# A change to a kernel

A Trainium2 kernel in Tile for eight cores. Each change is traced through the code before it is run; then its result is given, and at the end why.

## The inputs

From the reference program:

~~~python
D_MODEL = 2048
BATCH = 1
SEQ = 256
DEPTH = 1
N_META = 16
GRID_W = 64
ROW_WIN = 8
COL_WIN = 16
NA_HEAD_DIM = 64
NA_WIDTH = D_MODEL // 2
NA_HEADS = NA_WIDTH // NA_HEAD_DIM
SSM_WIDTH = D_MODEL // 2
SSM_GROUP = 16
SSM_GROUPS = SSM_WIDTH // SSM_GROUP
SSM_STATE = 64
DT_MIN = 1e-3
DT_MAX = 1e-1
D_FF = ((8 * D_MODEL // 3 + 255) // 256) * 256
CONV_W = 3
RMS_EPS = 1e-6
IN_SPLITS = [NA_WIDTH, 2 * NA_WIDTH, 3 * NA_WIDTH, 3 * NA_WIDTH + SSM_WIDTH,
             3 * NA_WIDTH + SSM_WIDTH + D_MODEL]
IN_COLS = 3 * NA_WIDTH + SSM_WIDTH + 2 * D_MODEL
kernel_name = "hybrid_natten_s5_convffn_encoder"
~~~

The reference program's inputs, by name, type and shape, before any split over the cores:

~~~text
x: bfloat16 [1, 256, 2048]
meta_tokens: bfloat16 [16, 2048]
norm1_g: bfloat16 [1, 2048]
w_in: bfloat16 [1, 2048, 8192]
na_rpb: bfloat16 [1, 16, 15, 31]
ssm_lam_re: bfloat16 [1, 2, 64, 64]
ssm_lam_im: bfloat16 [1, 2, 64, 64]
ssm_log_step: bfloat16 [1, 2, 64]
ssm_b_re: bfloat16 [1, 2, 64, 64, 16]
ssm_b_im: bfloat16 [1, 2, 64, 64, 16]
ssm_c_re: bfloat16 [1, 2, 64, 16, 64]
ssm_c_im: bfloat16 [1, 2, 64, 16, 64]
ssm_d: bfloat16 [1, 1024]
w_glu: bfloat16 [1, 1024, 1024]
w_proj_na: bfloat16 [1, 1024, 2048]
w_proj_ssm: bfloat16 [1, 1024, 2048]
w_out: bfloat16 [1, 2048, 2048]
norm2_g: bfloat16 [1, 2048]
w_up: bfloat16 [1, 2048, 11264]
conv_w: bfloat16 [1, 3, 5632]
conv_b: bfloat16 [1, 5632]
w_down: bfloat16 [1, 5632, 2048]
final_g: bfloat16 [2048]
~~~

## The kernel

This version passes the check below. Parts that the changes do not touch are left out, as marked.

~~~python
import math
import concourse.bass as bass
import concourse.tile as tile
from concourse import mybir
BF = mybir.dt.bfloat16
F32 = mybir.dt.float32
ACT = mybir.ActivationFunctionType
ALU = mybir.AluOpType
AX = mybir.AxisListType
D = 2048
L = 272
NM = 16
FFC = 704
EPS = 1e-6
NEG = -1e30
TC = 8
NCH = L // TC
TOK = [(0, NM), (NM, 128), (NM + 128, 128)]
C0 = 14
M2 = L - C0
TOK2 = [(0, 2), (2, 128), (130, 128)]
NP = 17
def input_shard_spec():
    s8 = ("core_a", "core_b", "hbm")
    return {
# ... lines 26 to 44 left out
def kernel(tc: tile.TileContext, ins: dict, outs: list) -> None:
    nc = tc.nc
    V, S, G, T, SP = nc.vector, nc.scalar, nc.gpsimd, nc.tensor, nc.sync
    RG = [list(range(8))]
    out2 = outs[0].rearrange("b l d -> (b l) d")
    pid = SP.partition_id()
    with (
        tc.sbuf_pool(name="sb", bufs=1) as sb,
        tc.tile_pool(name="ps", bufs=4, space=bass.MemoryType.PSUM) as psp,
    ):
        def ps(shape, dt=F32, name="pt", tag="P"):
            return psp.tile(shape, dt, name=name, tag=tag)
        def tl(shape, dt, name, tag=None):
            return sb.tile(shape, dt, name=name, tag=tag or name)
        def after(dma, ins):
            tc.add_manual_dep(dma.ins, ins.ins.name,
                              mybir.DependencyInfo(mybir.DependencyClass.Sync, mybir.DependencyReason.DATA))
        yg = tl([128, 8, M2], BF, "yg")
        og = tl([128, 8, M2], BF, "og")
        zg = tl([128, 8, M2], BF, "zg")
        mg = [tl([128, 8, M2], BF, f"mg{i}") for i in range(2)]
        hg = [tl([128, 8, M2], BF, f"hg{i}") for i in range(2)]
        pg = tl([8, M2], F32, "pg")
        shared = [yg, og, zg, pg] + mg + hg
        with tc.collective(replica_groups=RG, shared_outs=[t[:] for t in shared], sems=len(shared)) as cc:
            slot = {id(t): s for t, s in zip(shared, cc.sems)}
            def gather(dst, src, pat):
                s = slot[id(dst)]
                inc = cc.remote_dma_broadcast_einops(dst[:], src, remote_sem=s, repeat=pat)
                cc.wait_inc(s, inc, acquire=[dst[:]])
            stp = tl([96, 2], BF, "stp")
            vecs = tl([96, 128], BF, "vecs")
            vecg = tl([32, 128], BF, "vecg")
            vecc = tl([96, 128], BF, "vecc")
            for t in (vecs, vecg, vecc):
                V.memset(t[:], 0.0)
            SP.dma_start(out=vecs[32:40, :], in_=ins["ssm_lam_re"][0].rearrange("d (p g) n -> (d p) (g n)", g=2))
            SP.dma_start(out=vecs[40:48, :], in_=ins["ssm_lam_im"][0].rearrange("d (p g) n -> (d p) (g n)", g=2))
            SP.dma_start(out=stp[64:72, :], in_=ins["ssm_log_step"][0].rearrange("d (p g) -> (d p) g", g=2))
            xm = tl([NM, D], BF, "xm")
            xh = [tl([128, 2, 1024], BF, f"xh{i}") for i in range(2)]
            SP.dma_start(out=xm[:], in_=ins["meta_tokens"][:, :])
            for hf in range(2):
                SP.dma_start(out=xh[hf][:], in_=ins["x"][0, :, hf * 1024:(hf + 1) * 1024]
                             .rearrange("(t p) c -> p t c", p=128))
            def xsrc(c, f):
                if c == 0:
                    return xm[:, f * 128:(f + 1) * 128]
                return xh[f // 8][:, c - 1, (f % 8) * 128:(f % 8 + 1) * 128]
            SP.dma_start(out=vecg[0:16, :], in_=ins["norm1_g"][0, :].rearrange("(t p) -> t p", p=128))
            braw = tl([128, 2, 8, 16], BF, "braw")
            craw = tl([128, 2, 2, 64], BF, "craw")
            for ri, nm in enumerate(["re", "im"]):
                G.dma_start(out=braw[:, ri], in_=bass.AP(ins["ssm_b_" + nm][:].tensor, 0, [[16, 128], [2048, 8], [1, 16]]))
            for ri, nm in enumerate(["re", "im"]):
                G.dma_start(out=craw[:, ri, :, :], in_=ins["ssm_c_" + nm][0].rearrange("d g c n -> (g c) d n"))
            idf = tl([128, 128], F32, "idf")
            idb = tl([128, 128], BF, "idb")
            idr = tl([128, 128], BF, "idr")
            wrm = tl([128, 128], BF, "wrm")
# ... lines 105 to 115 left out
            V.memset(onesf[:], 1.0)
            isd = 1.0 / math.sqrt(D)
            wps_ = ps([128, 128], F32, "warm", tag="S")
            for _ in range(36):
                T.matmul(wps_[:], wrm[:], wrm[:], start=True, stop=True)
            kti = tl([128, 2, 17 + NCH], F32, "kti")
            for d, lo, n, stp_, base in [(0, 0, 8, -1, 7), (1, 0, 8, 1, 0), (0, 8, 9, 1, 0), (1, 8, 9, -1, 8),
                                         (0, 17, NCH, TC, 0), (1, 17, NCH, -TC, TC * (NCH - 1))]:
                G.iota(kti[:, d, lo:lo + n], pattern=[[stp_, n]], base=base, channel_multiplier=0,
                       allow_small_or_imprecise_dtypes=True)
            fp = tl([128, 2, 8, 8, 2, 16], BF, "fp")
            gp = tl([128, 2, 8, 9, 2, 16], BF, "gp")
            kb = tl([128, 2, 9, 4, 32], BF, "kb")
            u4 = tl([128, 4, L], BF, "u4")
            sel = tl([128, 4, 224], BF, "sel")
            sd = tl([128, 2, 8, NCH + 2], BF, "sd")
            mi = tl([128, 4, 2, 16], F32, "mi")
            G.memset(fp[:].rearrange("s r a b c d -> s (r a b c d)").bitcast(F32), 0.0)
            G.memset(gp[:].rearrange("s r a b c d -> s (r a b c d)").bitcast(F32), 0.0)
            G.memset(mi[:], 0.0)
            G.memset(mi[:, :, 0, :], 1.0)
            G.memset(sel[:], 0.0)
            G.memset(kb[:].rearrange("s d k p c -> s (d k p c)").bitcast(F32), 0.0)
            G.memset(u4[:], 0.0)
# ... lines 140 to 142 left out
            wi = {}
            def load_win(n, idx, cuts):
                t = tl([128, 16, 128], BF, "wi_" + n, tag=f"w4_{idx}")
                m = 16 // cuts
                for c in range(cuts):
                    SP.dma_start(out=t[:, c * m:(c + 1) * m, :],
                                 in_=w_in[c * m * 128:(c + 1) * m * 128, bass.ds(col[n], 128)]
                                 .rearrange("(t p) n -> p t n", p=128))
                wi[n] = t
# ... lines 152 to 163 left out
            for j, (n, off) in enumerate([("gn", 4096), ("gs", 6144)]):
                for hlf in range(2):
                    t = tl([128, 8, 256], BF, f"wi_{n}{hlf}", tag=[["w4_4", "w4_5"], ["w4_0", "xm"]][j][hlf])
                    SP.dma_start(out=t[:], in_=w_in[hlf * 1024:(hlf + 1) * 1024, bass.ds(pid * 256 + off, 256)]
                                 .rearrange("(t p) n -> p t n", p=128))
                    gw[n, hlf] = t
            SP.dma_start(out=vecc[16:18, :], in_=ins["norm2_g"][0, :].rearrange("(t p) -> t p", p=128))
            SP.dma_start(out=vecc[18:19, :], in_=ins["ssm_d"][0:1, :])
            for i in range(4):
                src = ins["conv_w"][0, i, :] if i < 3 else ins["conv_b"][0, :]
                SP.dma_start(out=vecc[72 + 6 * i:77 + 6 * i, :], in_=src[0:640].rearrange("(t p) -> t p", p=128))
                SP.dma_start(out=vecc[77 + 6 * i:78 + 6 * i, 0:64], in_=src[640:704].rearrange("(t p) -> t p", p=64))
            wglu = tl([128, 8, 128], BF, "wglu")
            SP.dma_start(out=wglu[:], in_=ins["w_glu"][0].rearrange("(t p) n -> p t n", p=128))
            def rows_to_cols(vec, n, name):
                vps = ps([128, 96], BF, "vps", tag="S")
                T.transpose(vps[:, 0:n], vec[0:n, :], idb[0:n, 0:n])
                vf = tl([128, n], F32, name)
                V.tensor_copy(vf[:], vps[:, 0:n])
                return vf
            V.tensor_copy(vecs[64:72, :].rearrange("p (g n) -> p g n", g=2),
                          stp[64:72, :].unsqueeze(2).to_broadcast([8, 2, 64]))
            vfs = rows_to_cols(vecs, 96, "vfs")
            lre = vfs[:, 32:40]
            lim = vfs[:, 40:48]
            g1 = rows_to_cols(vecg, 32, "vfg")
            step = tl([128, 8], F32, "step")
            S.activation(out=step[:], in_=vfs[:, 64:72], func=ACT.Exp)
            ea = tl([128, 8], F32, "ea")
            th = tl([128, 8], F32, "th")
# ... lines 194 to 201 left out
            NQ = 17 + NCH
# ... lines 203 to 206 left out
            MAGIC = 12582912.0
            TWO_PI = 6.283185
# ... lines 209 to 224 left out
            snc, csc = trc
            xT = tl([128, 16, L], BF, "xT")
            hh = tl([128, 16, L], BF, "hh")
            hl = tl([128, 16, L], BF, "hl")
            sums = ps([128, L], F32, "sums")
            for b, f0 in enumerate(range(0, 16, 3)):
                fs = range(f0, min(16, f0 + 3))
                m = len(fs)
                xp = ps([128, 3, L], BF, "xp")
                for f in fs:
                    for c, (o, n) in enumerate(TOK):
                        T.transpose(xp[:, f - f0, o:o + n], xsrc(c, f), idb[0:n, 0:n])
                if b % 2:
                    V.tensor_copy(xT[:, f0:f0 + m, :], xp[:, 0:m, :])
                else:
                    S.copy(out=xT[:, f0:f0 + m, :], in_=xp[:, 0:m, :])
                for f in fs:
                    V.tensor_scalar(out=hh[:, f, :], in0=xT[:, f, :], scalar1=g1[:, f:f + 1],
                                    scalar2=None, op0=ALU.mult)
                sqx = tl([128, 3, L], BF, f"sqx{b}", tag=f"pb{b % 2}")
                V.tensor_tensor(out=sqx[:, 0:m], in0=xT[:, f0:f0 + m, :], in1=xT[:, f0:f0 + m, :], op=ALU.mult)
                for f in fs:
                    T.matmul(sums[:], onesb[:], sqx[:, f - f0], start=(f == 0), stop=(f == 15))
            r1b = tl([128, L], F32, "r1b")
            S.activation(out=r1b[:], in_=sums[:], func=ACT.Abs_reciprocal_sqrt, scale=1.0 / D, bias=epsc[:])
            def proj(w, rhss):
                p = ps([128, L])
                n = len(rhss) * 16
                i = 0
                for r in rhss:
                    for k in range(16):
                        T.matmul(p[:], w(k), r[:, k, :], start=(i == 0), stop=(i == n - 1))
                        i += 1
                return p
# ... lines 259 to 261 left out
            for p in range(4):
                for jj in range(4):
                    o_, i_ = u4[32 * jj:32 * jj + 32, p, 0:L - jj], u[32 * p:32 * p + 32, jj:L]
                    if jj == 3 and p < 3:
                        S.copy(out=o_, in_=i_)
                    else:
                        V.tensor_copy(o_, i_)
            magv = mag[:].rearrange("s d p k -> s (d p) k")
            pr = tl([128, 8, 17], F32, "pr")
# ... lines 271 to 312 left out
            V.tensor_tensor(out=bb[:, 1], in0=b2[:, 0], in1=b1[:, 1], op=ALU.subtract)
            def times_powers(dst, px, n, nm, re_terms, im_terms, peng):
                for ri, (x0, p0, x1, p1, op) in enumerate([re_terms, im_terms]):
                    ts = []
                    for q_, (x_, p_) in enumerate([(x0, p0), (x1, p1)]):
                        t = tl([128, 8, n, 16], BF, f"{nm}{ri}{q_}", tag=f"{nm}{q_}")
                        peng.tensor_tensor(out=t[:], in0=px[:, p_], in1=x_.unsqueeze(2).to_broadcast([128, 8, n, 16]), op=ALU.mult)
                        ts.append(t)
                    for g in range(2):
                        sl = slice(64 * g, 64 * g + 64)
                        V.tensor_tensor(out=dst[sl, ri, :, :, g, :], in0=ts[0][sl], in1=ts[1][sl], op=op)
            times_powers(fp, pxf, 8, "tf", (bb[:, 0], 0, bb[:, 1], 1, ALU.subtract), (bb[:, 0], 1, bb[:, 1], 0, ALU.add), V)
            cm = tl([128, 2, 2, 2, 64], BF, "cm")
            msk = tl([128, 2], F32, "msk")
            mt = tl([128, 128], F32, "mt")
            V.tensor_tensor(out=mt[:], in0=idf[:], in1=mi[:].rearrange("s a b c -> s (a b c)"), op=ALU.mult)
            V.tensor_reduce(out=msk[:, 0:1], in_=mt[:], axis=AX.X, op=ALU.add)
            V.tensor_scalar(out=msk[:, 1:2], in0=msk[:, 0:1], scalar1=-1.0, scalar2=1.0, op0=ALU.mult, op1=ALU.add)
            for g in range(2):
                V.tensor_scalar(out=cm[:, :, :, g, :], in0=craw[:], scalar1=msk[:, g:g + 1], scalar2=None, op0=ALU.mult)
            ct = tl([128, 2, 8, 16], BF, "ct")
            cps = ps([128, 4, 128], BF, "cps", tag="S")
# ... lines 335 to 344 left out
            for b8 in range(4):
                tp = ps([128, 8, 128], BF, "tp", tag="S")
                for i in range(8):
                    ix = b8 * 8 + i
                    ri, dp, j4 = ix // 16, (ix // 2) % 8, ix % 2
                    T.transpose(tp[:, i, :], fp[:, ri, dp, 4 * j4:4 * j4 + 4].rearrange("s j g c -> s (j g c)"), idb[:])
                S.copy(out=wxv[:, b8 * 8:b8 * 8 + 8, :], in_=tp[:])
            for jj in range(4):
                G.tensor_copy(sel[:, jj, 96:128], idb[:, 32 * jj:32 * jj + 32])
            u4v = u4[:].rearrange("s p (c j) -> s p c j", j=TC)
            xps = [ps([128, 8, NCH], F32, f"xs{ri}", tag="S") for ri in range(2)]
# ... lines 356 to 384 left out
            for d in range(2):
                kps = ps([128, 9, 32], F32, "kps", tag="S")
                for p in range(4):
                    dp = d * 4 + p
                    for ri in range(2):
                        T.matmul(kps[32 * p:32 * p + 32, :, :],
                                 fp[:, ri, dp, 7 if d == 0 else 0].rearrange("s g c -> s (g c)"),
                                 gp[:, ri, dp].rearrange("s k g c -> s k (g c)"),
                                 start=(ri == 0), stop=(ri == 1), tile_position=(0, 32 * p))
                for p in range(4):
                    S.copy(out=kb[32 * p:32 * p + 32, d, :, p, :], in_=kps[32 * p:32 * p + 32])
            vfc = rows_to_cols(vecc, 96, "vfc")
            g2 = vfc[:, 16:18]
            dgd = tl([128, 128], BF, "dgd")
            V.tensor_scalar(out=dgd[:], in0=idf[:], scalar1=vfc[:, 18:19], scalar2=None, op0=ALU.mult)
            def cw(i, t, n=128):
                return vfc[0:n, 72 + 6 * i + t:73 + 6 * i + t]
            yps = ps([128, NCH, TC], F32, "yps", tag="S")
            uv = u[:].rearrange("s (c j) -> s c j", j=TC)
            T.matmul(yps[:], dgd[:], uv, start=True, stop=False)
            for tau in range(8):
                for d in range(2):
# ... lines 407 to 431 left out
            y = tl([128, M2], BF, "y")
            S.activation(out=y[:], in_=yps[:].rearrange("s c j -> s (c j)")[:, C0:L], func=ACT.Gelu_apprx_tanh)
            gather(yg, y[:], "R p f -> S p R f")
            for f in range(16):
                V.scalar_tensor_tensor(out=hl[:, f, :], in0=xT[:, f, :], scalar=g1[:, f:f + 1],
                                       in1=hh[:, f, :], op0=ALU.mult, op1=ALU.subtract)
            r1t = tl([128, 3], F32, "r1t")
            rtp = ps([128, 4], F32, "rtp")
            for c, (o, n) in enumerate(TOK):
                T.matmul(rtp[0:n, c:c + 1], r1b[0:1, o:o + n], onesf[0:1, 0:1], start=True, stop=True)
            V.tensor_copy(r1t[0:NM, 0:1], rtp[0:NM, 0:1])
            V.tensor_copy(r1t[:, 1:3], rtp[:, 1:3])
# ... lines 444 to 465 left out
            xo = tl([128, 3, 256], BF, "xo")
            SP.dma_start(out=xo[0:2, 0, :], in_=ins["meta_tokens"][C0:NM, bass.ds(pid * 256, 256)])
            SP.dma_start(out=xo[:, 1:3, :], in_=ins["x"][0, :, bass.ds(pid * 256, 256)]
                         .rearrange("(t p) n -> p t n", p=128))
            gfb = tl([128, 256], BF, "gfb")
            SP.dma_start(out=gfb[:], in_=ins["final_g"][:].partition_broadcast(128))
            for r in range(2):
                v_ = bt[64 * r:64 * r + 64].rearrange("s h i c -> s (h i) c")
# ... lines 474 to 481 left out
            for h in range(2):
# ... lines 483 to 485 left out
                for qt in range(2):
                    i = h * 2 + qt
                    qs = slice(NM + 128 * qt, NM + 128 * qt + 128)
                    sp = ps([128, L], F32, "sp")
                    pb = tl([128, L], BF, f"pb_{i}", tag=f"pb{i % 2}")
                    T.matmul(sp[:], q[hs, qs], kk[hs, :], start=True, stop=False)
                    T.matmul(sp[:, NM:L], idr[:], bt[:, h, 2 - 2 * qt:6 - 2 * qt, :].rearrange("s i c -> s (i c)"),
                             start=False, stop=True)
                    V.tensor_reduce(out=mx[:, i:i + 1], in_=sp[:], axis=AX.X, op=ALU.max, negate=True)
# ... lines 495 to 523 left out
                T.matmul(op_[hs, 0:NM], vt[0:NM, 0, hs], pmt[:, 32 * h:32 * h + NM], start=True, stop=True)
            o = tl([128, M2], BF, "o")
            V.tensor_copy(o[:], op_[:, C0:L])
            gather(og, o[:], "R p f -> S p R f")
            def gate_mm(w):
                p = ps([128, M2])
                for k in range(16):
                    T.matmul(p[:], w(k), hh[:, k, C0:L], start=(k == 0), stop=(k == 15))
                return p
            sg = {}
            for n, sc in [("gn", 0.5), ("gs", 0.25)]:
                for i in range(2):
                    gps = gate_mm(lambda k: gw[n, k // 8][:, k % 8, i * 128:(i + 1) * 128])
                    gt = tl([128, M2], BF, f"gt{n}{i}")
                    V.tensor_tensor(out=gt[:], in0=gps[:], in1=r1b[:, C0:L], op=ALU.mult)
                    S.activation(out=gt[:], in_=gt[:], func=ACT.Tanh, scale=0.5)
                    V.tensor_scalar(out=gt[:], in0=gt[:], scalar1=sc, scalar2=sc, op0=ALU.mult, op1=ALU.add)
                    sg[n, i] = gt
            wua, wub = [], []
            w_up = ins["w_up"][0]
            for lst, w, lo, tags in [(wua, 384, 0, ["xT", "xh0", "xh1", "hl"]), (wub, 320, 384, ["fp", "gp", "wx", "hh"])]:
                for kq in range(4):
                    t = tl([128, 2, 4, w], BF, f"wu{w}_{kq}", tag=tags[kq])
                    for ah in range(2):
                        SP.dma_start(out=t[:, ah], in_=w_up[kq * 512:(kq + 1) * 512, bass.ds(pid * FFC + ah * 5632 + lo, w)]
                                     .rearrange("(t p) n -> p t n", p=128))
                    lst.append(t)
            def wup(k, ah, i):
                lst, c = (wua, i) if i < 3 else (wub, i - 3)
                return lst[k // 4][:, ah, k % 4, c * 128:(c + 1) * 128]
            wtl = tl([128, 16, 128], BF, "wtl", tag="xm")
            for kq in range(4):
                G.tensor_copy(wtl[:, 4 * kq:4 * kq + 4].rearrange("p t (a n) -> p a t n", a=2), wub[kq][:, :, :, 256:320])
            gl = ps([128, M2])
            for r in range(8):
                T.matmul(gl[:], wglu[:, r, :], yg[:, r, :], start=(r == 0), stop=(r == 7))
            tg_ = tl([128, M2], F32, "tglu")
            S.activation(out=tg_[:], in_=gl[:], func=ACT.Tanh, scale=0.5)
            z = tl([128, M2], BF, "z")
            V.scalar_tensor_tensor(out=z[:], in0=tg_[:], scalar=1.0, in1=y[:], op0=ALU.add, op1=ALU.mult)
            gather(zg, z[:], "R p f -> S p R f")
            mt_ = [tl([128, M2], F32, f"mt{i}") for i in range(2)]
            for i in range(2):
                yn = ps([128, M2])
                for r in range(8):
                    T.matmul(yn[:], wpn[:, r, i * 128:(i + 1) * 128], og[:, r, :], start=(r == 0), stop=(r == 7))
                V.tensor_tensor(out=mt_[i][:], in0=yn[:], in1=sg["gn", i][:], op=ALU.mult)
            mxs = tl([128, 2, M2], BF, "mxs")
            for i in range(2):
# ... lines 573 to 575 left out
                t = tl([128, M2], F32, f"mz{i}")
                V.tensor_tensor(out=t[:], in0=yz[:], in1=sg["gs", i][:], op=ALU.mult)
                V.tensor_tensor(out=mxs[:, i, :], in0=t[:], in1=mt_[i][:], op=ALU.add)
                gather(mg[i], mxs[:, i, :], "R p f -> S p R f")
            wd = []
            wdv = ins["w_down"][0].rearrange("(r f) n -> f r n", f=FFC)
            for i in range(6):
                n = 128 if i < 5 else 64
                t = tl([n, 8, 256], BF, f"wd{i}", tag=["w4_1", "w4_2", "w4_3", "w4_0", "tf0", "tf1"][i])
                SP.dma_start(out=t[:], in_=wdv[i * 128:i * 128 + n, :, :])
                wd.append(t)
            h2 = tl([128, 2, M2], BF, "h2")
            hs_ = tl([128, 2, M2], BF, "hs")
            sq = tl([128, 2, M2], BF, "sq")
            hps = [ps([128, M2], F32, "hp") for _ in range(2)]
# ... lines 591 to 594 left out
            for j in range(2):
                for i in range(2):
# ... lines 597 to 601 left out
                    if j == 0:
                        continue
                    V.tensor_scalar(out=hs_[:, i, :], in0=hp[:], scalar1=g2[:, i:i + 1], scalar2=None, op0=ALU.mult)
                    gather(hg[i], hs_[:, i, :], "R p f -> S p R f")
                    S.activation(out=sq[:, i, :], in_=hp[:], func=ACT.Square, scale=isd)
                    S.copy(out=h2[:, i, :], in_=hp[:])
            pps = ps([1, M2], F32, "pps", tag="S")
            for i in range(2):
                T.matmul(pps[:], onesb[:, 0:1], sq[:, i, :], start=(i == 0), stop=(i == 1))
            psb = tl([1, M2], F32, "psb")
            V.tensor_copy(psb[:], pps[:])
            gather(pg, psb[:], "R p f -> S (R p) f")
            r2p = ps([128, M2], F32, "r2p", tag="S")
            T.matmul(r2p[:], onesf[:], pg[:], start=True, stop=True)
            r2b = tl([128, M2], F32, "r2b")
            S.activation(out=r2b[:], in_=r2p[:], func=ACT.Abs_reciprocal_sqrt, bias=epsc[:])
        FO = [0, 1, 2, 3, 5, 4]
        ag = [tl([128 if i < 5 else 64, 8, 256], BF, f"ag{i}", tag=["yg", "og", "zg", "mg0", "mg1", "kb"][i]) for i in range(6)]
        fg = [tl([128, 8, 258], BF, f"fg{i}", tag=["pxf", "pxg"][i]) for i in range(2)]
        shared = ag + fg
        with tc.collective(replica_groups=RG, shared_outs=[t[:] for t in shared], sems=len(shared)) as cc:
            slot = {id(t): s for t, s in zip(shared, cc.sems)}
            for i in FO:
                n = 128 if i < 5 else 64
                def up(sl, m, o_):
                    p = ps([128, M2 - 1])
                    for j in range(2):
                        for r in range(8):
                            T.matmul(p[0:m, 0:M2 - o_], sl(2 * r + j), hg[j][:, r, o_:M2], start=(j == 0 and r == 0),
                                     stop=(j == 1 and r == 7))
                    return p
# ... lines 633 to 648 left out
                V.scalar_tensor_tensor(out=cv[:], in0=av[:, 2:258], scalar=cw(2, i, n), in1=cv[:], op0=ALU.mult, op1=ALU.add)
                S.activation(out=cv[:], in_=cv[:], func=ACT.Gelu_apprx_tanh)
                at = tl([n, 256], BF, f"at{i}", tag=["q", "kk", "r1b", "gtgs0", "gtgn0", "gtgn1"][i])
                V.tensor_tensor(out=at[:], in0=cv[:], in1=gv[:], op=ALU.mult)
                gather(ag[i], at[:], "R p f -> S p R f")
            mo = tl([128, 2], F32, "mo")
            for tt in range(2):
                fps = ps([128, 256], F32, f"fps{tt}", tag="S")
                for j in range(2):
                    T.matmul(fps[:, j * 128:(j + 1) * 128], h2[:, j, 2 + tt * 128:2 + (tt + 1) * 128], idb[:],
                             start=(j == 0), stop=False)
                for i in FO:
                    n = 128 if i < 5 else 64
                    for r in range(8):
                        T.matmul(fps[:], ag[i][0:n, r, tt * 128:(tt + 1) * 128], wd[i][0:n, r, :],
                                 start=False, stop=(i == FO[-1] and r == 7))
                fm = tl([128, 258], BF, f"fm{tt}", tag=f"mt{tt}")
                junk2 = tl([128, 256], BF, f"junk2{tt}", tag=f"mz{tt}")
                S.activation(out=junk2[:], in_=fps[:], func=ACT.Square, scale=isd,
                             accum_out=mo[:, tt:tt + 1])
                V.tensor_tensor(out=fm[:, 0:256], in0=fps[:], in1=gfb[:], op=ALU.mult)
# ... lines 670 to 683 left out
~~~

## The check

Each version is built for the chip and then run in the instruction-level simulator with its race detector on. The run must end, and the outputs must be finite and agree with the reference within bounds. A version can fail by a data race, a semaphore race, a deadlock, NaN or inf, wrong values, a read of memory that it has not written, or a refusal by the build. The simulator fills memory that was never written with NaN and refuses most reads of bytes that still belong to an earlier tile. Tile gives a tile its slot at its first write; tiles of one tag take their slots in the order in which the code first writes them, while other ready work may be reordered; a deadlock over slots is found when the kernel is built. The race detector takes semaphore waits and drains, with what follows from them, as order. Queue order serves between TensorE's matmuls and transposes, except in the row-tile case below; on another engine it does not order a compute instruction's write after an earlier compute instruction's read, whatever the distance. It also counts as data races, when nothing orders them, two engines on one PSUM bank and 32-partition quadrant, reads included; two matmuls from different row tiles of one tiling mode into one bank and quadrant; and two Pool instructions in which different Q7 cores both read or both write the same 16 partitions, the cores being counted from each operand's start partition. A wait on an engine's compute instruction covers its earlier compute instructions. Most reads of SBUF or PSUM bytes last written under another tensor's name are refused, padding included.

## Change 1, to the kernel above

~~~diff
--- before.py
+++ after.py
@@ -50,10 +50,10 @@
     pid = SP.partition_id()
     with (
         tc.sbuf_pool(name="sb", bufs=1) as sb,
-        tc.tile_pool(name="ps", bufs=4, space=bass.MemoryType.PSUM) as psp,
+        tc.tile_pool(name="ps", bufs=3, space=bass.MemoryType.PSUM) as psp,
     ):
         def ps(shape, dt=F32, name="pt", tag="P"):
-            return psp.tile(shape, dt, name=name, tag=tag)
+            return psp.tile(shape, dt, name=name, tag=tag, bufs=2 if tag == "X" else 3)
         def tl(shape, dt, name, tag=None):
             return sb.tile(shape, dt, name=name, tag=tag or name)
         def after(dma, ins):
@@ -71,11 +71,13 @@
             def gather(dst, src, pat):
                 s = slot[id(dst)]
                 inc = cc.remote_dma_broadcast_einops(dst[:], src, remote_sem=s, repeat=pat)
+                trig_ = cc.last_trigger
                 cc.wait_inc(s, inc, acquire=[dst[:]])
+                return trig_
             stp = tl([96, 2], BF, "stp")
             vecs = tl([96, 128], BF, "vecs")
             vecg = tl([32, 128], BF, "vecg")
-            vecc = tl([96, 128], BF, "vecc")
+            vecc = tl([32, 128], BF, "vecc")
             for t in (vecs, vecg, vecc):
                 V.memset(t[:], 0.0)
             SP.dma_start(out=vecs[32:40, :], in_=ins["ssm_lam_re"][0].rearrange("d (p g) n -> (d p) (g n)", g=2))
@@ -91,13 +93,9 @@
                 if c == 0:
                     return xm[:, f * 128:(f + 1) * 128]
                 return xh[f // 8][:, c - 1, (f % 8) * 128:(f % 8 + 1) * 128]
+            SP.dma_start(out=vecg[16:18, :], in_=ins["norm2_g"][0, :].rearrange("(t p) -> t p", p=128))
+            SP.dma_start(out=vecg[18:19, :], in_=ins["ssm_d"][0:1, :])
             SP.dma_start(out=vecg[0:16, :], in_=ins["norm1_g"][0, :].rearrange("(t p) -> t p", p=128))
-            braw = tl([128, 2, 8, 16], BF, "braw")
-            craw = tl([128, 2, 2, 64], BF, "craw")
-            for ri, nm in enumerate(["re", "im"]):
-                G.dma_start(out=braw[:, ri], in_=bass.AP(ins["ssm_b_" + nm][:].tensor, 0, [[16, 128], [2048, 8], [1, 16]]))
-            for ri, nm in enumerate(["re", "im"]):
-                G.dma_start(out=craw[:, ri, :, :], in_=ins["ssm_c_" + nm][0].rearrange("d g c n -> (g c) d n"))
             idf = tl([128, 128], F32, "idf")
             idb = tl([128, 128], BF, "idb")
             idr = tl([128, 128], BF, "idr")
@@ -116,8 +114,14 @@
             V.memset(onesf[:], 1.0)
             isd = 1.0 / math.sqrt(D)
             wps_ = ps([128, 128], F32, "warm", tag="S")
-            for _ in range(36):
+            for _ in range(56):
                 T.matmul(wps_[:], wrm[:], wrm[:], start=True, stop=True)
+            braw = tl([128, 2, 8, 16], BF, "braw")
+            craw = tl([128, 2, 2, 64], BF, "craw")
+            for ri, nm in enumerate(["re", "im"]):
+                G.dma_start(out=braw[:, ri], in_=bass.AP(ins["ssm_b_" + nm][:].tensor, 0, [[16, 128], [2048, 8], [1, 16]]))
+            for ri, nm in enumerate(["re", "im"]):
+                G.dma_start(out=craw[:, ri, :, :], in_=ins["ssm_c_" + nm][0].rearrange("d g c n -> (g c) d n"))
             kti = tl([128, 2, 17 + NCH], F32, "kti")
             for d, lo, n, stp_, base in [(0, 0, 8, -1, 7), (1, 0, 8, 1, 0), (0, 8, 9, 1, 0), (1, 8, 9, -1, 8),
                                          (0, 17, NCH, TC, 0), (1, 17, NCH, -TC, TC * (NCH - 1))]:
@@ -129,11 +133,8 @@
             u4 = tl([128, 4, L], BF, "u4")
             sel = tl([128, 4, 224], BF, "sel")
             sd = tl([128, 2, 8, NCH + 2], BF, "sd")
-            mi = tl([128, 4, 2, 16], F32, "mi")
             G.memset(fp[:].rearrange("s r a b c d -> s (r a b c d)").bitcast(F32), 0.0)
             G.memset(gp[:].rearrange("s r a b c d -> s (r a b c d)").bitcast(F32), 0.0)
-            G.memset(mi[:], 0.0)
-            G.memset(mi[:, :, 0, :], 1.0)
             G.memset(sel[:], 0.0)
             G.memset(kb[:].rearrange("s d k p c -> s (d k p c)").bitcast(F32), 0.0)
             G.memset(u4[:], 0.0)
@@ -167,12 +168,6 @@
                     SP.dma_start(out=t[:], in_=w_in[hlf * 1024:(hlf + 1) * 1024, bass.ds(pid * 256 + off, 256)]
                                  .rearrange("(t p) n -> p t n", p=128))
                     gw[n, hlf] = t
-            SP.dma_start(out=vecc[16:18, :], in_=ins["norm2_g"][0, :].rearrange("(t p) -> t p", p=128))
-            SP.dma_start(out=vecc[18:19, :], in_=ins["ssm_d"][0:1, :])
-            for i in range(4):
-                src = ins["conv_w"][0, i, :] if i < 3 else ins["conv_b"][0, :]
-                SP.dma_start(out=vecc[72 + 6 * i:77 + 6 * i, :], in_=src[0:640].rearrange("(t p) -> t p", p=128))
-                SP.dma_start(out=vecc[77 + 6 * i:78 + 6 * i, 0:64], in_=src[640:704].rearrange("(t p) -> t p", p=64))
             wglu = tl([128, 8, 128], BF, "wglu")
             SP.dma_start(out=wglu[:], in_=ins["w_glu"][0].rearrange("(t p) n -> p t n", p=128))
             def rows_to_cols(vec, n, name):
@@ -187,6 +182,7 @@
             lre = vfs[:, 32:40]
             lim = vfs[:, 40:48]
             g1 = rows_to_cols(vecg, 32, "vfg")
+            g2 = g1[:, 16:18]
             step = tl([128, 8], F32, "step")
             S.activation(out=step[:], in_=vfs[:, 64:72], func=ACT.Exp)
             ea = tl([128, 8], F32, "ea")
@@ -226,7 +222,8 @@
             xT = tl([128, 16, L], BF, "xT")
             hh = tl([128, 16, L], BF, "hh")
             hl = tl([128, 16, L], BF, "hl")
-            sums = ps([128, L], F32, "sums")
+            sums = ps([128, L], F32, "sums", tag="X")
+            sqs = []
             for b, f0 in enumerate(range(0, 16, 3)):
                 fs = range(f0, min(16, f0 + 3))
                 m = len(fs)
@@ -239,12 +236,19 @@
                 else:
                     S.copy(out=xT[:, f0:f0 + m, :], in_=xp[:, 0:m, :])
                 for f in fs:
-                    V.tensor_scalar(out=hh[:, f, :], in0=xT[:, f, :], scalar1=g1[:, f:f + 1],
-                                    scalar2=None, op0=ALU.mult)
-                sqx = tl([128, 3, L], BF, f"sqx{b}", tag=f"pb{b % 2}")
-                V.tensor_tensor(out=sqx[:, 0:m], in0=xT[:, f0:f0 + m, :], in1=xT[:, f0:f0 + m, :], op=ALU.mult)
-                for f in fs:
-                    T.matmul(sums[:], onesb[:], sqx[:, f - f0], start=(f == 0), stop=(f == 15))
+                    if f - f0 == 2:
+                        S.activation(out=hh[:, f, :], in_=xT[:, f, :], func=ACT.Copy, scale=g1[:, f:f + 1])
+                    else:
+                        V.tensor_scalar(out=hh[:, f, :], in0=xT[:, f, :], scalar1=g1[:, f:f + 1],
+                                        scalar2=None, op0=ALU.mult)
+                sqx = tl([128, 3, L], BF, f"sqx{b}", tag=["pb0", "pb1", "tg0", "tg1", "tf0", "tf1"][b])
+                sqs.append(sqx)
+                if b in (2, 4):
+                    S.activation(out=sqx[:, 0:m], in_=xT[:, f0:f0 + m, :], func=ACT.Square)
+                else:
+                    (G if b < 2 else V).tensor_tensor(out=sqx[:, 0:m], in0=xT[:, f0:f0 + m, :], in1=xT[:, f0:f0 + m, :], op=ALU.mult)
+            for f in range(16):
+                T.matmul(sums[:], onesb[:], sqs[f // 3][:, f % 3], start=(f == 0), stop=(f == 15))
             r1b = tl([128, L], F32, "r1b")
             S.activation(out=r1b[:], in_=sums[:], func=ACT.Abs_reciprocal_sqrt, scale=1.0 / D, bias=epsc[:])
             def proj(w, rhss):
@@ -262,8 +266,10 @@
             for p in range(4):
                 for jj in range(4):
                     o_, i_ = u4[32 * jj:32 * jj + 32, p, 0:L - jj], u[32 * p:32 * p + 32, jj:L]
-                    if jj == 3 and p < 3:
+                    if jj == 3:
                         S.copy(out=o_, in_=i_)
+                    elif jj == 2:
+                        G.tensor_copy(o_, i_)
                     else:
                         V.tensor_copy(o_, i_)
             magv = mag[:].rearrange("s d p k -> s (d p) k")
@@ -324,9 +330,8 @@
             times_powers(fp, pxf, 8, "tf", (bb[:, 0], 0, bb[:, 1], 1, ALU.subtract), (bb[:, 0], 1, bb[:, 1], 0, ALU.add), V)
             cm = tl([128, 2, 2, 2, 64], BF, "cm")
             msk = tl([128, 2], F32, "msk")
-            mt = tl([128, 128], F32, "mt")
-            V.tensor_tensor(out=mt[:], in0=idf[:], in1=mi[:].rearrange("s a b c -> s (a b c)"), op=ALU.mult)
-            V.tensor_reduce(out=msk[:, 0:1], in_=mt[:], axis=AX.X, op=ALU.add)
+            V.tensor_reduce(out=msk[:, 0:1], in_=idf[:].rearrange("s (a g c) -> s a g c", g=2, c=16)[:, :, 0, :],
+                            axis=AX.XY, op=ALU.add)
             V.tensor_scalar(out=msk[:, 1:2], in0=msk[:, 0:1], scalar1=-1.0, scalar2=1.0, op0=ALU.mult, op1=ALU.add)
             for g in range(2):
                 V.tensor_scalar(out=cm[:, :, :, g, :], in0=craw[:], scalar1=msk[:, g:g + 1], scalar2=None, op0=ALU.mult)
@@ -348,7 +353,7 @@
                     ix = b8 * 8 + i
                     ri, dp, j4 = ix // 16, (ix // 2) % 8, ix % 2
                     T.transpose(tp[:, i, :], fp[:, ri, dp, 4 * j4:4 * j4 + 4].rearrange("s j g c -> s (j g c)"), idb[:])
-                S.copy(out=wxv[:, b8 * 8:b8 * 8 + 8, :], in_=tp[:])
+                (V.tensor_copy if b8 % 2 else S.copy)(wxv[:, b8 * 8:b8 * 8 + 8, :], tp[:])
             for jj in range(4):
                 G.tensor_copy(sel[:, jj, 96:128], idb[:, 32 * jj:32 * jj + 32])
             u4v = u4[:].rearrange("s p (c j) -> s p c j", j=TC)
@@ -393,12 +398,8 @@
                                  start=(ri == 0), stop=(ri == 1), tile_position=(0, 32 * p))
                 for p in range(4):
                     S.copy(out=kb[32 * p:32 * p + 32, d, :, p, :], in_=kps[32 * p:32 * p + 32])
-            vfc = rows_to_cols(vecc, 96, "vfc")
-            g2 = vfc[:, 16:18]
             dgd = tl([128, 128], BF, "dgd")
-            V.tensor_scalar(out=dgd[:], in0=idf[:], scalar1=vfc[:, 18:19], scalar2=None, op0=ALU.mult)
-            def cw(i, t, n=128):
-                return vfc[0:n, 72 + 6 * i + t:73 + 6 * i + t]
+            V.tensor_scalar(out=dgd[:], in0=idf[:], scalar1=g1[:, 18:19], scalar2=None, op0=ALU.mult)
             yps = ps([128, NCH, TC], F32, "yps", tag="S")
             uv = u[:].rearrange("s (c j) -> s c j", j=TC)
             T.matmul(yps[:], dgd[:], uv, start=True, stop=False)
@@ -432,9 +433,45 @@
             y = tl([128, M2], BF, "y")
             S.activation(out=y[:], in_=yps[:].rearrange("s c j -> s (c j)")[:, C0:L], func=ACT.Gelu_apprx_tanh)
             gather(yg, y[:], "R p f -> S p R f")
-            for f in range(16):
+            def gate_mm(w):
+                p = ps([128, M2], tag="X")
+                for k in range(16):
+                    T.matmul(p[:], w(k), hh[:, k, C0:L], start=(k == 0), stop=(k == 15))
+                return p
+            sg = {}
+            for n, sc in [("gn", 0.5), ("gs", 0.25)]:
+                for i in range(2):
+                    gps = gate_mm(lambda k: gw[n, k // 8][:, k % 8, i * 128:(i + 1) * 128])
+                    gt = tl([128, M2], BF, f"gt{n}{i}")
+                    V.tensor_tensor(out=gt[:], in0=gps[:], in1=r1b[:, C0:L], op=ALU.mult)
+                    S.activation(out=gt[:], in_=gt[:], func=ACT.Tanh, scale=0.5)
+                    V.tensor_scalar(out=gt[:], in0=gt[:], scalar1=sc, scalar2=sc, op0=ALU.mult, op1=ALU.add)
+                    sg[n, i] = gt
+            w_up = ins["w_up"][0]
+            wus = [None] * 8
+            def load_wu(pieces, behind=None):
+                for j in pieces:
+                    w, lo = (384, 0) if j < 4 else (320, 384)
+                    kq = j % 4
+                    t = tl([128, 2, 4, w], BF, f"wu{j}", tag=["xT", "xh0", "xh1", "hl", "fp", "gp", "wx", "hh"][j])
+                    for ah in range(2):
+                        d_ = SP.dma_start(out=t[:, ah], in_=w_up[kq * 512:(kq + 1) * 512, bass.ds(pid * FFC + ah * 5632 + lo, w)]
+                                          .rearrange("(t p) n -> p t n", p=128))
+                        if behind is not None:
+                            after(d_, behind)
+                    wus[j] = t
+            def wup(k, ah, i):
+                j, c = (k // 4, i) if i < 3 else (4 + k // 4, i - 3)
+                return wus[j][:, ah, k % 4, c * 128:(c + 1) * 128]
+            load_wu([1, 2])
+            for f in range(8):
                 V.scalar_tensor_tensor(out=hl[:, f, :], in0=xT[:, f, :], scalar=g1[:, f:f + 1],
                                        in1=hh[:, f, :], op0=ALU.mult, op1=ALU.subtract)
+            for f0 in range(8, 16, 2):
+                hx = tl([128, 2, L], F32, f"hx{f0}", tag="rnd")
+                fs = slice(f0, f0 + 2)
+                G.tensor_tensor(out=hx[:], in0=xT[:, fs, :], in1=g1[:, fs].unsqueeze(2).to_broadcast([128, 2, L]), op=ALU.mult)
+                G.tensor_tensor(out=hl[:, fs, :], in0=hx[:], in1=hh[:, fs, :], op=ALU.subtract)
             r1t = tl([128, 3], F32, "r1t")
             rtp = ps([128, 4], F32, "rtp")
             for c, (o, n) in enumerate(TOK):
@@ -467,6 +504,10 @@
             SP.dma_start(out=xo[0:2, 0, :], in_=ins["meta_tokens"][C0:NM, bass.ds(pid * 256, 256)])
             SP.dma_start(out=xo[:, 1:3, :], in_=ins["x"][0, :, bass.ds(pid * 256, 256)]
                          .rearrange("(t p) n -> p t n", p=128))
+            SP.dma_start(out=vecc[0:15, :], in_=ins["conv_w"][0, :, 0:640].rearrange("i (t p) -> i t p", p=128))
+            SP.dma_start(out=vecc[15:20, :], in_=ins["conv_b"][0, 0:640].rearrange("(t p) -> t p", p=128))
+            SP.dma_start(out=vecc[20:23, 0:64], in_=ins["conv_w"][0, :, 640:704])
+            SP.dma_start(out=vecc[23:24, 0:64], in_=ins["conv_b"][0:1, 640:704])
             gfb = tl([128, 256], BF, "gfb")
             SP.dma_start(out=gfb[:], in_=ins["final_g"][:].partition_broadcast(128))
             for r in range(2):
@@ -486,7 +527,7 @@
                 for qt in range(2):
                     i = h * 2 + qt
                     qs = slice(NM + 128 * qt, NM + 128 * qt + 128)
-                    sp = ps([128, L], F32, "sp")
+                    sp = ps([128, L], F32, "sp", tag="X")
                     pb = tl([128, L], BF, f"pb_{i}", tag=f"pb{i % 2}")
                     T.matmul(sp[:], q[hs, qs], kk[hs, :], start=True, stop=False)
                     T.matmul(sp[:, NM:L], idr[:], bt[:, h, 2 - 2 * qt:6 - 2 * qt, :].rearrange("s i c -> s (i c)"),
@@ -524,36 +565,12 @@
                 T.matmul(op_[hs, 0:NM], vt[0:NM, 0, hs], pmt[:, 32 * h:32 * h + NM], start=True, stop=True)
             o = tl([128, M2], BF, "o")
             V.tensor_copy(o[:], op_[:, C0:L])
-            gather(og, o[:], "R p f -> S p R f")
-            def gate_mm(w):
-                p = ps([128, M2])
-                for k in range(16):
-                    T.matmul(p[:], w(k), hh[:, k, C0:L], start=(k == 0), stop=(k == 15))
-                return p
-            sg = {}
-            for n, sc in [("gn", 0.5), ("gs", 0.25)]:
-                for i in range(2):
-                    gps = gate_mm(lambda k: gw[n, k // 8][:, k % 8, i * 128:(i + 1) * 128])
-                    gt = tl([128, M2], BF, f"gt{n}{i}")
-                    V.tensor_tensor(out=gt[:], in0=gps[:], in1=r1b[:, C0:L], op=ALU.mult)
-                    S.activation(out=gt[:], in_=gt[:], func=ACT.Tanh, scale=0.5)
-                    V.tensor_scalar(out=gt[:], in0=gt[:], scalar1=sc, scalar2=sc, op0=ALU.mult, op1=ALU.add)
-                    sg[n, i] = gt
-            wua, wub = [], []
-            w_up = ins["w_up"][0]
-            for lst, w, lo, tags in [(wua, 384, 0, ["xT", "xh0", "xh1", "hl"]), (wub, 320, 384, ["fp", "gp", "wx", "hh"])]:
-                for kq in range(4):
-                    t = tl([128, 2, 4, w], BF, f"wu{w}_{kq}", tag=tags[kq])
-                    for ah in range(2):
-                        SP.dma_start(out=t[:, ah], in_=w_up[kq * 512:(kq + 1) * 512, bass.ds(pid * FFC + ah * 5632 + lo, w)]
-                                     .rearrange("(t p) n -> p t n", p=128))
-                    lst.append(t)
-            def wup(k, ah, i):
-                lst, c = (wua, i) if i < 3 else (wub, i - 3)
-                return lst[k // 4][:, ah, k % 4, c * 128:(c + 1) * 128]
-            wtl = tl([128, 16, 128], BF, "wtl", tag="xm")
-            for kq in range(4):
-                G.tensor_copy(wtl[:, 4 * kq:4 * kq + 4].rearrange("p t (a n) -> p a t n", a=2), wub[kq][:, :, :, 256:320])
+            t_o = gather(og, o[:], "R p f -> S p R f")
+            vfc = rows_to_cols(vecc, 32, "vfc")
+            def cw(i, t, n=128):
+                c = 5 * i + t if t < 5 else 20 + i
+                return vfc[0:n, c:c + 1]
+            load_wu([0, 3], t_o)
             gl = ps([128, M2])
             for r in range(8):
                 T.matmul(gl[:], wglu[:, r, :], yg[:, r, :], start=(r == 0), stop=(r == 7))
@@ -561,7 +578,8 @@
             S.activation(out=tg_[:], in_=gl[:], func=ACT.Tanh, scale=0.5)
             z = tl([128, M2], BF, "z")
             V.scalar_tensor_tensor(out=z[:], in0=tg_[:], scalar=1.0, in1=y[:], op0=ALU.add, op1=ALU.mult)
-            gather(zg, z[:], "R p f -> S p R f")
+            t_z = gather(zg, z[:], "R p f -> S p R f")
+            load_wu([4, 5], t_z)
             mt_ = [tl([128, M2], F32, f"mt{i}") for i in range(2)]
             for i in range(2):
                 yn = ps([128, M2])
@@ -576,14 +594,8 @@
                 t = tl([128, M2], F32, f"mz{i}")
                 V.tensor_tensor(out=t[:], in0=yz[:], in1=sg["gs", i][:], op=ALU.mult)
                 V.tensor_tensor(out=mxs[:, i, :], in0=t[:], in1=mt_[i][:], op=ALU.add)
-                gather(mg[i], mxs[:, i, :], "R p f -> S p R f")
-            wd = []
-            wdv = ins["w_down"][0].rearrange("(r f) n -> f r n", f=FFC)
-            for i in range(6):
-                n = 128 if i < 5 else 64
-                t = tl([n, 8, 256], BF, f"wd{i}", tag=["w4_1", "w4_2", "w4_3", "w4_0", "tf0", "tf1"][i])
-                SP.dma_start(out=t[:], in_=wdv[i * 128:i * 128 + n, :, :])
-                wd.append(t)
+                t_m = gather(mg[i], mxs[:, i, :], "R p f -> S p R f")
+            load_wu([6, 7], t_m)
             h2 = tl([128, 2, M2], BF, "h2")
             hs_ = tl([128, 2, M2], BF, "hs")
             sq = tl([128, 2, M2], BF, "sq")
@@ -602,7 +614,7 @@
                     if j == 0:
                         continue
                     V.tensor_scalar(out=hs_[:, i, :], in0=hp[:], scalar1=g2[:, i:i + 1], scalar2=None, op0=ALU.mult)
-                    gather(hg[i], hs_[:, i, :], "R p f -> S p R f")
+                    t_h = gather(hg[i], hs_[:, i, :], "R p f -> S p R f")
                     S.activation(out=sq[:, i, :], in_=hp[:], func=ACT.Square, scale=isd)
                     S.copy(out=h2[:, i, :], in_=hp[:])
             pps = ps([1, M2], F32, "pps", tag="S")
@@ -613,8 +625,20 @@
             gather(pg, psb[:], "R p f -> S (R p) f")
             r2p = ps([128, M2], F32, "r2p", tag="S")
             T.matmul(r2p[:], onesf[:], pg[:], start=True, stop=True)
+            wtl = tl([128, 16, 128], BF, "wtl", tag="xm")
+            for kq in range(4):
+                G.tensor_copy(wtl[:, 4 * kq:4 * kq + 4].rearrange("p t (a n) -> p a t n", a=2), wus[4 + kq][:, :, :, 256:320])
             r2b = tl([128, M2], F32, "r2b")
             S.activation(out=r2b[:], in_=r2p[:], func=ACT.Abs_reciprocal_sqrt, bias=epsc[:])
+        wd = [None] * 6
+        wdv = ins["w_down"][0].rearrange("(r f) n -> f r n", f=FFC)
+        def load_wd(pieces, behind):
+            for i in pieces:
+                n = 128 if i < 5 else 64
+                t = tl([n, 8, 256], BF, f"wd{i}", tag=["w4_1", "w4_2", "w4_3", "w4_0", "tf0", "tf1"][i])
+                after(SP.dma_start(out=t[:], in_=wdv[i * 128:i * 128 + n, :, :]), behind)
+                wd[i] = t
+        load_wd([0, 1, 2], t_h)
         FO = [0, 1, 2, 3, 5, 4]
         ag = [tl([128 if i < 5 else 64, 8, 256], BF, f"ag{i}", tag=["yg", "og", "zg", "mg0", "mg1", "kb"][i]) for i in range(6)]
         fg = [tl([128, 8, 258], BF, f"fg{i}", tag=["pxf", "pxg"][i]) for i in range(2)]
@@ -624,7 +648,7 @@
             for i in FO:
                 n = 128 if i < 5 else 64
                 def up(sl, m, o_):
-                    p = ps([128, M2 - 1])
+                    p = ps([128, M2 - 1], tag="P" if o_ == 1 else "X")
                     for j in range(2):
                         for r in range(8):
                             T.matmul(p[0:m, 0:M2 - o_], sl(2 * r + j), hg[j][:, r, o_:M2], start=(j == 0 and r == 0),
@@ -650,18 +674,24 @@
                 S.activation(out=cv[:], in_=cv[:], func=ACT.Gelu_apprx_tanh)
                 at = tl([n, 256], BF, f"at{i}", tag=["q", "kk", "r1b", "gtgs0", "gtgn0", "gtgn1"][i])
                 V.tensor_tensor(out=at[:], in0=cv[:], in1=gv[:], op=ALU.mult)
-                gather(ag[i], at[:], "R p f -> S p R f")
+                t_a = gather(ag[i], at[:], "R p f -> S p R f")
+                if i == FO[0]:
+                    load_wd([3, 4, 5], t_a)
             mo = tl([128, 2], F32, "mo")
-            for tt in range(2):
-                fps = ps([128, 256], F32, f"fps{tt}", tag="S")
-                for j in range(2):
-                    T.matmul(fps[:, j * 128:(j + 1) * 128], h2[:, j, 2 + tt * 128:2 + (tt + 1) * 128], idb[:],
-                             start=(j == 0), stop=False)
-                for i in FO:
+            fpss = [ps([128, 256], F32, f"fps{tt}", tag="S") for tt in range(2)]
+            with tc.manual_schedule(engines={mybir.EngineType.PE}):
+                for tt in range(2):
+                    for j in range(2):
+                        T.matmul(fpss[tt][:, j * 128:(j + 1) * 128], h2[:, j, 2 + tt * 128:2 + (tt + 1) * 128], idb[:],
+                                 start=(j == 0), stop=False)
+                a_, z_ = FO[:-1], FO[-1]
+                for tt, i in [(0, i) for i in a_] + [(1, i) for i in a_[:2]] + [(0, z_)] + [(1, i) for i in a_[2:] + [z_]]:
                     n = 128 if i < 5 else 64
                     for r in range(8):
-                        T.matmul(fps[:], ag[i][0:n, r, tt * 128:(tt + 1) * 128], wd[i][0:n, r, :],
-                                 start=False, stop=(i == FO[-1] and r == 7))
+                        T.matmul(fpss[tt][:], ag[i][0:n, r, tt * 128:(tt + 1) * 128], wd[i][0:n, r, :],
+                                 start=False, stop=(i == z_ and r == 7))
+            for tt in range(2):
+                fps = fpss[tt]
                 fm = tl([128, 258], BF, f"fm{tt}", tag=f"mt{tt}")
                 junk2 = tl([128, 256], BF, f"junk2{tt}", tag=f"mz{tt}")
                 S.activation(out=junk2[:], in_=fps[:], func=ACT.Square, scale=isd,
~~~

### Trace

1. Hunks in order.
- PSUM: pool bufs 4 to 3, and `ps` gives tag X 2 slots, P and S 3 each.
- `gather` returns `cc.last_trigger`; `vecc` becomes 32 rows.
- norm2_g and ssm_d move to `vecg` rows 16 to 18. The braw/craw loads move below the warm-up, now 56 matmuls. `mi` goes.
- The vecc loads move down and change layout; `g2` becomes `g1[:, 16:18]`.
- x loop: `sums` in X, some `hh` on ScalarE, `sqx` in six tags on Pool, ScalarE or VectorE, sum matmuls after the loop.
- `u4` copies with jj = 2 go to Pool.
- The mask comes from a strided reduce; two `wxv` copies go to VectorE; `dgd` reads g1.
- The gate block moves up; w_up loads are split into `load_wu`; half of `hl` goes to Pool through `hx` (tag rnd).
- `sp` and some `up` tiles use X; w_down loads are split; the last matmuls are interleaved under `manual_schedule`.

2. PSUM count: P 3 + S 3 + X 2 = 8 tiles of one bank each, the eight banks. The passing version used 4 + 4. Does a shorter tag starve? `hps` holds two P slots with one left. `xps` holds two S slots with one left, and the two `fpss` hold two S slots. X rotates through `sums`, four gate tiles, four `sp`, then the `up` tiles, each released by an evacuation that needs no later X tile. No printed cycle exists; lines 356 to 384, 474 to 481, 483 to 485 and 495 to 523 are left out.

3. Columns. `vecg` rows 16, 17 and 18 are written by DMA after the memset and before `rows_to_cols(vecg, 32, "vfg")`, so `g1[:, 16:18]` and `g1[:, 18:19]` hold norm2_g and ssm_d. For `vecc`, three conv rows times five tiles fill 0 to 14, the bias 15 to 19, the 64-wide tails 20 to 23. `cw(0,0)` gives column 0, `cw(2,4)` gives 14, `cw(3,4)` gives 19, `cw(3,5)` gives 23, all matching. Unwritten tail bytes are zeros from the memset. One doubt remains: `vecc[0:15, :]` is [15,128] and its source [3,5,128]. Both have 1920 elements in the same order; whether the builder accepts unequal ranks is not shown.

4. Does moving the sum matmuls past the loop recycle a live `sqx`? The tags are pb0, pb1, tg0, tg1, tf0, tf1, one each for b = 0 to 5, so no tile waits on another of them. b = 0 covers f 0 to 2, b = 2 covers 6 to 8, and b = 5 covers only f = 15 at index 0, the one index written and read. `start` is at f = 0 and `stop` at 15, in one bank. The later users of tf and pb are first written after these reads. Closed.

5. ScalarE `ACT.Copy` with `scale=g1[:, f:f + 1]` takes a [128,1] scale, which ACTIVATE accepts. `hl` subtracts the `hh` actually stored, so a rounding difference cancels.

6. The `u4` copies. The lines are `o_, i_ = u4[32 * jj:32 * jj + 32, p, 0:L - jj], u[32 * p:32 * p + 32, jj:L]` and `G.tensor_copy(o_, i_)` at jj = 2.
- p = 0: reads u partitions 0 to 31, writes u4 partitions 64 to 95.
- p = 1: reads 32 to 63, writes 64 to 95.
- p = 3: reads 96 to 127, writes 64 to 95.
The check counts Q7 cores from each operand's start partition. A 32-partition operand therefore uses cores 0 and 1, so core 0 writes partitions 64 to 79 and core 1 writes 80 to 95. A 128-partition Pool instruction writes 64 to 79 with core 4 and 80 to 95 with core 5. The four copies agree with one another; full-height Pool instructions disagree with them.

7. Is the earlier `G.memset(u4[:], 0.0)` ordered before these copies? The Pool `sqx` of b = 0 and 1 follows the memset in the code. The sum matmuls wait on that `sqx`, `r1b` on the sums, and u presumably on r1b (lines 259 to 261 left out). The copy waits on u. Since a wait on an engine's compute instruction covers its earlier compute instructions, the memset is ordered if it is queued first, so the preceding side closes.

8. Is the following side ordered? Later in the code stands `G.tensor_copy(sel[:, jj, 96:128], idb[:, 32 * jj:32 * jj + 32])`. Its operands start at partition 0 with 128 partitions: core 2 reads idb partitions 32 to 47, and core 4 writes sel partitions 64 to 79. Its input is idb, made early, and its output sel was zeroed early by Pool itself. Neither is produced from u4, so no data dependency makes it wait on the u4 copies. The Trainium skill's GPSIMD engine reference says that consecutive Pool instructions are not a barrier between the Q7 cores: each core starts the next instruction when its own share is done. The u4 copy p = 1 reads partitions 32 to 63 with cores 0 and 1, and the sel copy reads them with cores 2 and 3. Every u4 copy writes 64 to 95 with cores 0 and 1, the sel copy with 4 and 5. That is the pair the check names: different cores both reading, or both writing, the same 16 partitions.

9. Could another wait order them by accident? TensorE waits on u4 for its products into `xps`, but that code comes after the sel copies. Pool work in lines 271 to 312 and 335 to 344 is left out; a wait there on something downstream of the u4 copies would help. The power tables and fp come from step sizes and B, not from u4. VectorE writes other partitions of u4 and need not wait for Pool's. No printed line orders the pair. If the detector also demanded shared bytes, it would close, since u4 and sel are different tensors; the check states partitions, as it states banks for PSUM.

10. Mask: `idf` viewed [128,4,2,16] at g = 0, reduced over XY, gives 1 where the 16-block index is even, as the removed mask did. `mi` has no other printed reader.

11. Pool `hl`: `hx` is [128,2,272] fp32, 2176 bytes per partition, SBUF only, full height from partition 0. Its four tiles share slot rnd and follow slot releases; f = 8 to 15 complete VectorE's 0 to 7.

12. Weight loads: `load_wu([1, 2])` takes xh0 and xh1 after the transposes. Pieces 0 and 3 wait for `t_o`, 4 and 5 for `t_z`, 6 and 7 for `t_m`. None of those triggers needs a w_up piece, so no cycle arises. `wtl` reads `wus[4]` to `wus[7]`, all loaded. `load_wd` fills 0 to 2 after `t_h` and 3 to 5 after the first `at` gather; the readers come later. `cc.last_trigger` is the builder's and unseen.

13. Last matmuls: each `fpss` tile has its own bank, `start` only at j = 0, and j = 1 overwrites clear bits. Block 4 is last for both tiles: (0,4) follows 0,1,2,3,5, and (1,4) ends the list. `stop` lands there. Correct.

14. Weighing. Values, slots and load order hold on the printed lines. The strongest fault is the partition-shifted Pool copy of u4 beside full-height Pool instructions, with no printed wait between them. Two doubts are weaker: the rank mismatch in the vecc load, and whether a left-out wait orders the Pool pair. The forecast is a data race reported on Pool.

Verdict before the run: it fails with a data race (chance of passing: 40 in 100).

### Result

The version passed the check.

## Why change 1 passed

A near version was refused by the build:

~~~text
ValueError: Not enough space for pool "sb" with 208.4375 kb per partition, max_allocated=0 in MemoryType.SB. There was 207.8740234375 kb per partition left
Pool allocated at kernel.py:61
~~~

From that version to this one:

~~~diff
--- before.py
+++ after.py
@@ -134,9 +134,6 @@
             sel = tl([128, 4, 224], BF, "sel")
             sd = tl([128, 2, 8, NCH + 2], BF, "sd")
-            mi = tl([128, 4, 2, 16], F32, "mi")
             G.memset(fp[:].rearrange("s r a b c d -> s (r a b c d)").bitcast(F32), 0.0)
             G.memset(gp[:].rearrange("s r a b c d -> s (r a b c d)").bitcast(F32), 0.0)
-            G.memset(mi[:], 0.0)
-            G.memset(mi[:, :, 0, :], 1.0)
             G.memset(sel[:], 0.0)
             G.memset(kb[:].rearrange("s d k p c -> s (d k p c)").bitcast(F32), 0.0)
@@ -334,7 +331,6 @@
             cm = tl([128, 2, 2, 2, 64], BF, "cm")
             msk = tl([128, 2], F32, "msk")
-            mt = tl([128, 128], F32, "mt")
-            V.tensor_tensor(out=mt[:], in0=idf[:], in1=mi[:].rearrange("s a b c -> s (a b c)"), op=ALU.mult)
-            V.tensor_reduce(out=msk[:, 0:1], in_=mt[:], axis=AX.X, op=ALU.add)
+            V.tensor_reduce(out=msk[:, 0:1], in_=idf[:].rearrange("s (a g c) -> s a g c", g=2, c=16)[:, :, 0, :],
+                            axis=AX.XY, op=ALU.add)
             V.tensor_scalar(out=msk[:, 1:2], in0=msk[:, 0:1], scalar1=-1.0, scalar2=1.0, op0=ALU.mult, op1=ALU.add)
             for g in range(2):
@@ -473,5 +469,5 @@
                                        in1=hh[:, f, :], op0=ALU.mult, op1=ALU.subtract)
             for f0 in range(8, 16, 2):
-                hx = tl([128, 2, L], F32, f"hx{f0}", tag="hx")
+                hx = tl([128, 2, L], F32, f"hx{f0}", tag="rnd")
                 fs = slice(f0, f0 + 2)
                 G.tensor_tensor(out=hx[:], in0=xT[:, fs, :], in1=g1[:, fs].unsqueeze(2).to_broadcast([128, 2, L]), op=ALU.mult)
~~~

The message gives the deciding rule: pool "sb" must fit in 207.8740234375 KiB per partition. The near version asked for 208.4375 KiB, which is 577 bytes too many.

The three differing places account for 3200 bytes:
- `mi` is [128, 4, 2, 16] fp32, 512 bytes.
- `mt` is [128, 128] fp32, 512 bytes.
- `hx` under its own tag is [128, 2, 272] fp32, 2176 bytes.

In this version the mask is one reduce over a view of `idf`, so `mi` and `mt` vanish. Those 1024 bytes alone cover the excess and leave 207.4375 KiB.

`tag="rnd"` puts `hx` under a tag whose other tiles are not printed; a tag's slots have the size of its largest tile. With `bufs=1`, as in pool "sb", sharing can never cost more bytes than two tags. If that tag already holds 2176 bytes, the total is 205.3125 KiB; its size is not printed.

The smaller mask still gives the right result. Index g = 0 of `"s (a g c) -> s a g c"` selects the even blocks of 16, which are the columns where `mi` was 1.

The Pool `u4` copies meet the earlier `G.memset(u4[:], 0.0)` on the same bytes with other cores. The likely order runs through the Pool `sqx`, the sum matmuls, `r1b` and u.

On a chip. No chip run of this version is shown, and a pass in the simulator leaves that open.

The trace in hindsight. Steps 8 and 9 went wrong. They paired `G.tensor_copy(sel[:, jj, 96:128], ...)` with the Pool `u4` copies. The core numbers are right, and the check counts partitions, so that the tensors differ does not clear the pair.

The false step was to let the lack of a printed wait stand for the lack of any wait, although step 9 itself noted that Pool work in lines 271 to 312 and 335 to 344 is left out. Step 9 also took the order of the code for the order of the Pool queue, although the `sel` copies need only `idb` and the zeroed `sel`, and ready work may be reordered. The detector reported nothing, so by the check's rule some wait orders the pair; which one is not printed.

No step added up SBUF. Step 11 computed the 2176 bytes of `hx` and step 10 noted that `mi` had no other printed reader, yet neither turned this into space. The diff shows part of the balance: 1024 bytes go with `mi` and `mt`, and `vfc` shrinks from 384 to 128 bytes.

The rank doubt in step 3 is answered: the build accepted the `vecc[0:15, :]` load.

To carry over. When a change adds a scratch tile to a nearly full SBUF pool, add the bytes of new tags against those of removed ones. Before calling two shifted Pool instructions a race, look for a wait that orders them, and lower the certainty where the Pool work between them is not printed.
